# A change to a kernel

A Trainium2 kernel in Tile. Each change is traced through the code before it is run; then its result is given, and at the end why.

## The inputs

From the reference program:

~~~python
D_MODEL = 1024
BATCH = 1
SEQ = 1024
DEPTH = 1
HEAD_DIM = 64
SWA_HEADS = 8
SWA_KV_HEADS = 2
SWA_WINDOW = 128
DSA_HEADS = 8
DSA_KV_RANK = 128
IDX_HEADS = 8
IDX_DIM = 64
IDX_TOPK_MAX = 256
DSA_QBLOCK = 128
REL_BUCKETS = 32
REL_MAX_DIST = 128
N_SELF_HEADS = SWA_HEADS + DSA_HEADS
MEM_LEN = 256
MEM_HEADS = 4
MEM_HEAD_DIM = D_MODEL // MEM_HEADS
D_FF = 4 * D_MODEL
DN_ALPHA = (2.0 * DEPTH) ** 0.25
DN_BETA = (8.0 * DEPTH) ** -0.25
LN_EPS = 1e-5
NEG_INF = -1e30
IN_SPLITS = (SWA_HEADS * HEAD_DIM,
             SWA_KV_HEADS * HEAD_DIM,
             SWA_KV_HEADS * HEAD_DIM,
             DSA_HEADS * HEAD_DIM,
             DSA_KV_RANK,
             IDX_HEADS * IDX_DIM,
             IDX_DIM,
             IDX_HEADS)
D_IN = sum(IN_SPLITS)
MIX_WIDTH = (SWA_HEADS + DSA_HEADS) * HEAD_DIM
kernel_name = "hybrid_swa_sink_dsa_deepnorm_block"
~~~

The reference program's inputs, by name, type and shape:

~~~text
x: float32 [1, 1024, 1024]
mem: float32 [1, 256, 1024]
ln_emb_g: float32 [1024]
ln_emb_b: float32 [1024]
w_in: float32 [1, 1024, 1992]
b_in: float32 [1, 1992]
swa_sinks: float32 [1, 8]
dsa_kv_norm_g: float32 [1, 128]
dsa_w_uk: float32 [1, 8, 128, 64]
dsa_w_uv: float32 [1, 8, 128, 64]
idx_k_ln_g: float32 [1, 64]
idx_k_ln_b: float32 [1, 64]
rel_bias: float32 [32, 16]
w_o: float32 [1, 1024, 1024]
b_o: float32 [1, 1024]
ln1_g: float32 [1, 1024]
ln1_b: float32 [1, 1024]
xa_wq: float32 [1, 1024, 1024]
xa_bq: float32 [1, 1024]
xa_wkv: float32 [1, 1024, 2048]
xa_bkv: float32 [1, 2048]
xa_wo: float32 [1, 1024, 1024]
xa_bo: float32 [1, 1024]
ln2_g: float32 [1, 1024]
ln2_b: float32 [1, 1024]
w_up: float32 [1, 1024, 4096]
b_up: float32 [1, 4096]
w_down: float32 [1, 4096, 1024]
b_down: float32 [1, 1024]
ln3_g: float32 [1, 1024]
ln3_b: float32 [1, 1024]
~~~

## The kernel

This version passes the check below. Parts that the changes do not touch are left out, as marked.

~~~python
import math
from contextlib import ExitStack
from functools import partial
import concourse.bass as bass
import concourse.tile as tile
from concourse import mybir
from concourse._compat import with_exitstack
from concourse.masks import make_identity
F32 = mybir.dt.float32
F32R = mybir.dt.float32r
BF = mybir.dt.bfloat16
I32 = mybir.dt.int32
U16 = mybir.dt.uint16
I16 = mybir.dt.int16
AF = mybir.ActivationFunctionType
OP = mybir.AluOpType
AX = mybir.AxisListType
T, D, M = 1024, 1024, 256
P = 128
KT = D // P
NB = T // P
H = 8
TOPK = 256
EPS = 1e-5
NEG = -1e30
ALPHA = 2.0 ** 0.25
BUCKETS = 32
NOSYNC = mybir.DependencyInfo(mybir.DependencyClass.NoSync, mybir.DependencyReason.DATA)
@with_exitstack
def kernel_body(ctx: ExitStack, tc: tile.TileContext, x, mem, ln_emb_g, ln_emb_b, w_in, b_in,
# ... lines 31 to 34 left out
    PE, ACT, DVE, POOL, SP = nc.tensor, nc.scalar, nc.vector, nc.gpsimd, nc.sync
# ... lines 36 to 38 left out
    def pool(name, bufs=1, **kw):
        return ctx.enter_context(tc.tile_pool(name=name, bufs=bufs, **kw))
    def sub_pool(name, side=None):
        st = ExitStack()
        kw = {} if side is None else {"side": side}
        return st, st.enter_context(tc.tile_pool(name=name, bufs=1, reuse_waits="tile", **kw))
    pers = pool("pers")
    dram = pool("dram", space=bass.MemoryType.DRAM)
    def psum_pool(name):
        st = ExitStack()
        return st, st.enter_context(tc.tile_pool(name=name, bufs=1, space=bass.MemoryType.PSUM, reuse_waits="tile"))
    pst, psum = psum_pool("psa")
    def f(ap):
        return ap.bitcast(F32)
    turn = {}
    def place(pl, names, shape, dt=F32):
        i = turn[names] = turn.get(names, -1) + 1
        tag = names[i % len(names)]
        return pl.tile(shape, dt, name=tag, tag=tag, bufs=4 if tag in ("wh", "wl", "wr") else 1)
    WH, WL, WR = ("wh",), ("wl",), ("wr",)
    FB, LT = ("fb0", "fb1"), ("lt0", "lt1")
    def row_src(v, off, n, parts=P):
        return bass.AP(tensor=v.tensor, offset=v.offset + off, ap=[[0, parts], [1, n]])
    def rows(pl, v, off, n, tag="row", bufs=3):
        r = pl.tile([P, n], F32, name="row", tag=tag, bufs=bufs)
        SP.dma_start(r, row_src(v, off, n))
        return r
    behind = {}
    def mm(o, a, b, start, stop):
        i = PE.matmul(o, a, b, start=start, stop=stop)
        for pace in behind.get("PE", ()):
            pace(i)
        return i
    class Pace:
        def __init__(self, lead, start, rate):
            self.lead, self.at, self.rate = lead, start, rate
        def __call__(self, i):
            k = int(self.at)
            if k < len(self.lead):
                tc.add_manual_dep(i.ins, self.lead[k].ins.name, NOSYNC, reason="pace")
            self.at += self.rate
    def mm3(o, pairs, first=True, last=True):
        n = len(pairs)
        for i, (ah, al, bh, bl) in enumerate(pairs):
            mm(o, ah, bh, first and i == 0, False)
            mm(o, ah, bl, False, False)
            mm(o, al, bh, False, last and i == n - 1)
    ident = pers.tile([P, P], F32)
    make_identity(nc, ident)
    neg_half = pers.tile([P, 1], F32)
    DVE.memset(neg_half, -0.5)
    def rstd_of(pl, var, n=1, scale=1.0, out=None):
        r = pl.tile([P, n], F32, name="rstd", bufs=4) if out is None else out
        DVE.tensor_scalar(r, var, scale, EPS, op0=OP.mult, op1=OP.add)
        POOL.tensor_tensor(out=r, in0=r, in1=neg_half[:, 0:1].to_broadcast([P, n]), op=OP.pow)
        return r
    def norm_rows(pl, src, o, g, b, width):
        ch = (width + 511) // 512
        st = pl.tile([P, ch, 6], F32, name="bst", bufs=3)
        for c in range(ch):
            DVE.bn_stats(st[:, c], src[:, c * 512:min(width, c * 512 + 512)])
        mv = pl.tile([P, 2], F32, name="mv", bufs=3)
        DVE.bn_aggr(mv, st)
        r = rstd_of(pl, mv[:, 1:2])
        DVE.scalar_tensor_tensor(o, src, mv[:, 0:1], g, op0=OP.subtract, op1=OP.mult)
        DVE.scalar_tensor_tensor(o, o, r[:, 0:1], b, op0=OP.mult, op1=OP.add)
    pw = pool("pw", side="right")
    def wload(src, r0, nk, c0, nc_, hi=(ACT,), lo=(POOL,)):
        wh, wl = [], []
        step = min(nk, 1024 // nc_)
        for k in range(0, nk, step):
            h, l = (place(pw, w, [P, step, nc_], F32R) for w in (WH, WL))
            r = r0 + k * P
            for i in range(2):
                raw = place(pw, WR, [P, 512])
                if step == 1:
                    ws = slice(i * 512, i * 512 + 512)
                    SP.dma_start(raw, src[r:r + P, c0 + i * 512:c0 + i * 512 + 512])
                    hs, ls = h[:, 0, ws], l[:, 0, ws]
                else:
                    n2 = step // 2
                    raw = raw.rearrange("p (k c) -> p k c", k=n2)
                    SP.dma_start(raw, src[r + i * n2 * P:r + (i + 1) * n2 * P, c0:c0 + nc_].rearrange("(k p) c -> p k c", p=P))
                    hs, ls = h[:, i * n2:(i + 1) * n2], l[:, i * n2:(i + 1) * n2]
                e = hi[(k // step * 2 + i) % len(hi)]
                if e is POOL:
                    POOL.tensor_scalar(hs, raw, 1.0, 1.0, op0=OP.mult, op1=OP.mult)
                elif e is DVE:
                    DVE.tensor_copy(hs, raw)
                else:
                    ACT.activation(hs, raw, AF.Copy)
                lo[i % len(lo)].tensor_tensor(out=ls, in0=raw, in1=f(hs), op=OP.subtract)
            wh += [h[:, i] for i in range(step)]
            wl += [l[:, i] for i in range(step)]
        return wh, wl
    def cols(w, c0, n=P):
        return [[t[:, c0:c0 + n] for t in part] for part in w]
    NCOL = 87
    EARLY = True
    colst = pers.tile([P, NCOL], F32)
    sinkn = pers.tile([P, 8], F32)
    iwt = pers.tile([P, NB, 8], F32)
    ast, pa = sub_pool("pa")
    cT = pa.tile([P, 2, T], F32R, name="cT")
    SCO = {}
    o0 = 0
    for n in range(2, NB):
        SCO[n] = o0
        o0 += (n + 1) * P
    fst, pf = sub_pool("pf")
    NWT = 5
    def wtile(shape, dt):
        return pf.tile(shape, dt, name="wt", tag="wt", bufs=NWT)
    xst, px = sub_pool("px")
    xT = px.tile([P, KT, 2, T], F32R)
    st0, p0 = sub_pool("p0")
    kT_d = dram.tile([KT, P, M], F32)
    vwo_d = dram.tile([D, D], F32)
    va_d = dram.tile([NB, P, P], F32)
    ik_d = dram.tile([2, 64, T], F32)
    ka_d = dram.tile([2, 2, 64, T], F32)
    qa_d = dram.tile([H, 2, 64, T], F32)
    qb_d = dram.tile([H, 2, 64, T], F32)
    kb_d = dram.tile([H, 2, 64, T], F32)
    o_d = dram.tile([8, 2, P, T], F32)
    bias_d = dram.tile([2, 8, P, 384], F32)
    brow_d = dram.tile([2, 8, 384], F32)
    xin = []
    def load_x(tb):
        xi = wtile([P, D], F32) if tb < NWT else p0.tile([P, D], F32, name="xq", bufs=NB - NWT)
        SP.dma_start(xi, x[tb * P:(tb + 1) * P])
        xin.append(xi)
    for tb in range(4):
        load_x(tb)
    def column_rows(vs, c0):
        n = sum(k for _, k in vs)
        cr = p0.tile([n, P], F32, name="cr%d" % c0)
        j = 0
        for v, k in vs:
            SP.dma_start(cr[j:j + k], bass.AP(tensor=v.tensor, offset=v.offset, ap=[[P, k], [1, P]]))
            j += k
        def turn_over():
            pc = psum.tile([P, 512], F32, name="tr", bufs=3)
            PE.transpose(pc[:, :n], cr, ident[:n, :n])
            DVE.tensor_copy(colst[:, c0:c0 + n], pc[:, :n])
        return turn_over
    emb = pers.tile([P, NB, 2], F32)
    C_EG, C_EB, C_QA, C_KA, C_QB, C_IQ, C_XQ, C_XK, C_XV, C_UP = 0, 8, 16, 20, 22, 27, 31, 39, 47, 55
    column_rows(((ln_emb_g, 8), (ln_emb_b, 8)), C_EG)()
    if EARLY:
        for tb in range(4, NB):
            load_x(tb)
    def bias_rows():
        tab = p0.tile([BUCKETS, 16], F32, name="tab")
        SP.dma_start(tab, rel_bias)
        oneh = p0.tile([BUCKETS, P + 1], F32, name="oneh")
# ... lines 195 to 197 left out
        for gidx in range(2):
            pb = psum.tile([P, 512], F32, name="mm", bufs=2)
            mm(pb[:8, :P + 1], tab[:, gidx * 8:gidx * 8 + 8], oneh, True, True)
            br = p0.tile([8, 384], F32, name="br", bufs=2)
# ... lines 202 to 204 left out
            else:
                far = p0.tile([8, 1], F32, name="far")
# ... lines 207 to 211 left out
    def bias_tile(pl, gidx, h, nh, bufs=2):
        bt = pl.tile([P, nh, 256], F32, name="bt%d" % gidx, bufs=bufs)
        s = bias_d[gidx, h]
        SP.dma_start(bt, bass.AP(tensor=s.tensor, offset=s.offset + 127, ap=[[383, P], [384 * P, nh], [1, 256]]))
        return bt
    def norm_x(tb):
        st = p0.tile([P, 2, 6], F32, name="bst", bufs=3)
        for c in range(2):
            DVE.bn_stats(st[:, c], xin[tb][:, c * 512:c * 512 + 512])
        mv = p0.tile([P, 2], F32, name="mv", bufs=3)
        DVE.bn_aggr(mv, st)
        r, nm = emb[:, tb, 0:1], emb[:, tb, 1:2]
        rstd_of(p0, mv[:, 1:2], out=r)
        DVE.tensor_scalar(nm, mv[:, 0:1], r, -1.0, op0=OP.mult, op1=OP.mult)
        ACT.activation(xin[tb], xin[tb], AF.Identity, scale=r, bias=nm)
    TW = 328
    TC = ((0, 640, 128), (128, 1280, 128), (256, 1920, 72))
    btok = p0.tile([P, TW], F32)
    for d0, s0, n in TC:
        SP.dma_start(btok[:, d0:d0 + n], row_src(b_in, s0, n))
    th = p0.tile([P, KT, TW], F32R)
    tl = p0.tile([P, KT, TW], F32R)
    for k in range(0, KT, 2):
        traw = p0.tile([P, 2, TW], F32, name="traw", bufs=2)
# ... lines 236 to 238 left out
        POOL.tensor_tensor(out=tl[:, k:k + 2], in0=traw, in1=f(th[:, k:k + 2]), op=OP.subtract)
# ... lines 240 to 242 left out
    def tok_cols(tb):
        p = psum.tile([P, 512], F32, name="mm", bufs=2)
        mm3(p[:, :TW], [(xT[:, k, 0, tb * P:tb * P + P], xT[:, k, 1, tb * P:tb * P + P], th[:, k], tl[:, k])
                        for k in range(KT)])
        tk = p0.tile([P, TW], F32, name="tk", bufs=2)
        DVE.tensor_tensor(out=tk, in0=p[:, :TW], in1=btok, op=OP.add)
        SP.dma_start(va_d[tb], tk[:, 0:P])
        DVE.tensor_scalar(iwt[:, tb], tk[:, 320:328], 8.0 ** -0.5, None, op0=OP.mult)
        sq = p0.tile([P, P], F32, name="sq", bufs=2)
        ss = p0.tile([P, 1], F32, name="ss", bufs=2)
        ACT.activation(sq, tk[:, P:2 * P], AF.Square, accum_out=ss)
        r = rstd_of(p0, ss, 1, 1.0 / P)
        ci = p0.tile([P, P + 64], F32, name="ci", bufs=2)
        DVE.scalar_tensor_tensor(ci[:, 0:P], tk[:, P:2 * P], r[:, 0:1], gk, op0=OP.mult, op1=OP.mult)
        norm_rows(p0, tk[:, 256:320], ci[:, P:P + 64], gi, bi, 64)
        pt = psum.tile([P, 512], F32, name="lg", bufs=3)
# ... lines 259 to 262 left out
        DVE.tensor_tensor(out=cT[:, 1, tb * P:tb * P + P], in0=pt[:, 0:P], in1=f(h), op=OP.subtract)
        ikt = p0.tile([64, 2, P], F32R, name="ikt", bufs=2)
        ACT.activation(ikt[:, 0], pt[0:64, P:2 * P], AF.Copy)
        DVE.tensor_tensor(out=ikt[:, 1], in0=pt[0:64, P:2 * P], in1=f(ikt[:, 0]), op=OP.subtract)
        SP.dma_start(ik_d[:, :, tb * P:tb * P + P].rearrange("l p t -> p l t"), f(ikt))
    def x_half(half, xns):
        for k in range(KT):
            p = psum.tile([P, 4, P], F32, name="tr", bufs=3)
            for i in range(4):
                PE.transpose(p[:, i], xns[i][:, k * P:(k + 1) * P], ident)
            t = p0.tile([P, 512], F32, name="xt", bufs=2)
            ACT.activation(t, p.rearrange("p i q -> p (i q)"), AF.Identity, scale=colst[:, C_EG + k:C_EG + k + 1],
                           bias=colst[:, C_EB + k:C_EB + k + 1])
            h = xT[:, k, 0, half * 512:half * 512 + 512]
            DVE.tensor_copy(h, t)
            DVE.tensor_tensor(out=xT[:, k, 1, half * 512:half * 512 + 512], in0=t, in1=f(h), op=OP.subtract)
    if not EARLY:
        for tb in range(4, NB):
            load_x(tb)
    for tb in range(4):
# ... lines 283 to 285 left out
    for tb in range(4, NB):
        norm_x(tb)
    x_half(1, xin[4:])
    for tb in range(NB):
# ... lines 290 to 292 left out
    HALVES = ((0, 512), (512, 512))
    pm = pool("pm", side="right", reuse_waits="tile")
    sst, psc = sub_pool("psc", "right")
    sc = psc.tile([P, o0], F32)
    s1, p1 = sub_pool("p1", "right")
    def kdup(pl, src, *names):
        kk = [place(pl, n, [P, T], F32R) for n in names]
        for hl in range(2):
            for e in range(2):
                SP.dma_start(f(kk[hl])[e * 64:e * 64 + 64], src[hl])
        return kk
    def load_q(pl, src, bufs):
        qs = pl.tile([P, T], F32R, name="qs", bufs=bufs)
        SP.dma_start(f(qs), src.rearrange("l p t -> (l p) t"))
        return qs
    nfill = [0]
    def fill_bank():
        nfill[0] += 1
        tag = ("mm", "lg", "tr")[nfill[0] % 3] if nfill[0] > NFIRST else "mm"
        return psum.tile([P, 512], F32, name="fill", tag=tag, bufs=2 if tag == "mm" else 3)
    NFIRST = 24
    def project(wh, wl, t0, n):
        p = fill_bank()
        mm3(p[:, :n], [(wh[k], wl[k], xT[:, k, 0, t0:t0 + n], xT[:, k, 1, t0:t0 + n]) for k in range(KT)])
        return p[:, :n]
    def project_iq(w, j):
        w = cols(w, j % 2 * P)
        bias = colst[:, C_IQ + j:C_IQ + j + 1]
        qs = [p1.tile([P, 768], F32R, name="qs", bufs=4) for _ in range(2)]
# ... lines 322 to 330 left out
    def split_store(p, bias, scale, dst, t0, n):
        q = wtile([P, 512], F32)
        ACT.activation(q[:, :n], p, AF.Identity, bias=bias, scale=scale)
        hl = wtile([P, 2, 512], F32R)
        POOL.tensor_scalar(hl[:, 0, :n], q[:, :n], 1.0, 1.0, op0=OP.mult, op1=OP.mult)
        POOL.tensor_tensor(out=hl[:, 1, :n], in0=q[:, :n], in1=f(hl[:, 0, :n]), op=OP.subtract)
        for e in range(2):
            SP.dma_start(dst[e, :, :, t0:t0 + n].rearrange("l p t -> p l t"), f(hl)[e * 64:e * 64 + 64, :, :n])
    bka = pers.tile([P, 1], F32)
    DVE.tensor_scalar(bka, colst[:, C_KA:C_KA + 1], 0.125, None, op0=OP.mult)
    FW = {}
    def proj_unit(c0, nw, cs, bias, scale, dst, t0, n):
        if cs == 0 and t0 == 0:
            FW["p"] = wload(w_in, 0, KT, c0, nw, (POOL,))
        split_store(project(*cols(FW["p"], cs), t0, n), bias, scale, dst, t0, n)
    def latent_weights(t, src):
        raw = wtile([P, H, 64], F32)
        SP.dma_start(raw, src.rearrange("h c d -> c h d"))
        raw = raw.rearrange("p h d -> p (h d)")
        ACT.activation(t[:, 0], raw, AF.Copy)
        POOL.tensor_tensor(out=t[:, 1], in0=raw, in1=f(t[:, 0]), op=OP.subtract)
        return t[:, 0], t[:, 1]
    zcol = pers.tile([P, 1], F32)
    DVE.memset(zcol, 0.0)
    def lat(key, src):
        t = wtile([P, 2, H * 64], F32R) if key == "uk" else pa.tile([P, 2, H * 64], F32R, name="uv")
        FW[key] = latent_weights(t, src)
    def latent_k(j, t0, n):
        ukh, ukl = FW["uk"]
        p = fill_bank()
        mm3(p, [(ukh[:, j * P:j * P + P], ukl[:, j * P:j * P + P], cT[:, 0, t0:t0 + n], cT[:, 1, t0:t0 + n])])
        split_store(p, zcol, 0.125, kb_d[2 * j:2 * j + 2], t0, n)
    memT = [place(pm, FB, [P, 4, 2, M], F32R) for _ in range(2)]
    def mem_t(mt, g):
        mr = wtile([P, 512], F32)
        SP.dma_start(mr, mem[mt * P:(mt + 1) * P, g * 512:g * 512 + 512])
        p = psum.tile([P, 4, P], F32, name="tr", bufs=3)
        for k in range(4):
            PE.transpose(p[:, k], mr[:, k * P:(k + 1) * P], ident)
        h = memT[g][:, :, 0, mt * P:mt * P + P]
        ACT.activation(h, p, AF.Copy)
        DVE.tensor_tensor(out=memT[g][:, :, 1, mt * P:mt * P + P], in0=p, in1=f(h), op=OP.subtract)
    def mem_proj(c):
        if c % 2 == 0:
            FW["w"] = wload(xa_wkv, 0, KT, c * P, 256, (ACT, DVE) if c < KT else (ACT,), lo=(POOL, DVE) if c < KT else (POOL,))
        wh, wl = cols(FW["w"], c % 2 * P)
        p = fill_bank()
        mm3(p[:, :M], [(wh[k], wl[k], memT[k // 4][:, k % 4, 0], memT[k // 4][:, k % 4, 1]) for k in range(KT)])
        return p[:, :M]
    def mem_k(c):
        p = mem_proj(c)
        o = wtile([P, 512], F32)
        ACT.activation(o[:, :M], p, AF.Identity, bias=colst[:, C_XK + c:C_XK + c + 1])
        SP.dma_start(kT_d[c], o[:, :M])
    def mem_v(h, d):
        if d == 0:
            FW["v", h] = wtile([P, 2, 2, M], F32R)
        vt = FW["v", h]
        p = mem_proj(8 + 2 * h + d)
        bv = colst[:, C_XV + 2 * h + d:C_XV + 2 * h + d + 1]
        ACT.activation(vt[:, d, 0], p, AF.Identity, bias=bv)
        DVE.scalar_tensor_tensor(vt[:, d, 1], p, bv, f(vt[:, d, 0]), op0=OP.add, op1=OP.subtract)
    def move_v():
        FW["vt"] = place(pm, FB, [P, 2, 2, 2, M], F32R)
        for i in range(2):
            SP.dma_start(f(FW["vt"])[:, i], f(FW["v", 2 + i]))
    def mem_vo(h, nh, late=False):
        if late:
            vt = FW["vt"][:, h % 2]
            wh, wl = wload(xa_wo, h * 256, 2, nh * 512, 512, (POOL,))
        else:
            vt = FW["v", h]
            if nh == 0:
                FW["o"] = wload(xa_wo, h * 256, 2, 0, D, lo=(POOL, DVE))
            wh, wl = cols(FW["o"], nh * 512, 512)
        for mt in range(2):
            ms = slice(mt * P, mt * P + P)
            p = psum.tile([P, 512], F32, name="mm", bufs=2) if late else fill_bank()
            mm3(p, [(vt[:, d, 0, ms], vt[:, d, 1, ms], wh[d], wl[d]) for d in range(2)])
            o = place(pw, WR, [P, 512]) if late else wtile([P, 512], F32)
            ACT.activation(o, p, AF.Copy)
            SP.dma_start(vwo_d[h * 256 + mt * P:h * 256 + mt * P + P, nh * 512:nh * 512 + 512], o)
    OPEN = 6
    fill = [(proj_unit, 512, P, 0, bka, 0.125, ka_d, t0, n) for t0, n in HALVES]
    for base, col, dst in ((0, C_QA, qa_d), (768, C_QB, qb_d)):
        for j in range(4):
            fill += [(proj_unit, base + j * P, 256, j % 2 * P, colst[:, col + j:col + j + 1], 1.0, dst[2 * j:2 * j + 2], t0, n)
                     for t0, n in HALVES]
    W2 = {}
    def bias_parts(h):
        b = bias_tile(W2['p'], 1, h, 1, 1)
        bb = W2['p'].tile([P, 2, 256], F32R, name="bb", bufs=2)
        ACT.activation(bb[:, 0], b[:, 0], AF.Copy)
        POOL.tensor_tensor(out=bb[:, 1], in0=b[:, 0], in1=f(bb[:, 0]), op=OP.subtract)
        return bb
    def loads(j):
        p2 = W2["p"]
        if j % 2 == 0:
            W2["KA"] = kdup(p2, ka_d[j // 2], ("KAh",), ("KAl",))
        qa = [load_q(p2, qa_d[2 * j + e], 6) for e in range(2)]
        bt = bias_tile(p2, 0, 2 * j, 2)
        qb = [load_q(p2, qb_d[2 * j + e], 6) for e in range(2)]
        return qa, bt, qb, [bias_parts(2 * j + e) for e in range(2)]
    def open_attention():
        xst.close()
        W2["s"], W2["p"] = sub_pool("p2")
        W2[0] = loads(0)
    small = [(mem_t, mt, g) for mt in range(2) for g in range(2)] + [(lat, "uk", dsa_w_uk)]
    small += [(latent_k, j, t0, n) for j in range(4) for t0, n in HALVES] + [(lat, "uv", dsa_w_uv)]
    heavy, fill = fill, []
    light = small[:5]
    lk, mk = small[5:], [(mem_k, c) for c in range(KT)]
    light += lk + mk
    tail = light[len(light) - 0:]
    light = light[:len(light) - 0]
    n0 = 2
    done = 0
    for i, u in enumerate(heavy):
        fill.append(u)
        want = max(0, (i - n0 + 1) * len(light) // (len(heavy) - n0))
        fill += light[done:want]
        done = max(done, want)
    fill += light[done:] + tail
    for h in range(4):
        fill += [(mem_v, h, d) for d in range(2)]
        if 0 < h < 3:
            fill += [(mem_vo, h - 1, nh) for nh in range(2)]
    fill.append((move_v,))
    fill.insert(len(fill) - OPEN, (open_attention,))
    fill.reverse()
    def fill_units(n):
        for _ in range(min(n, len(fill))):
            g, *a = fill.pop()
            g(*a)
    ik = kdup(p1, ik_d, ("ikh",), ("ikl",))
    cm = p1.tile([P, P], F32, name="cm")
    DVE.memset(cm, 0.0)
    POOL.affine_select(out=cm, in_=cm, pattern=[[-1, P]], compare_op=OP.is_ge, fill=NEG, base=0, channel_multiplier=1)
    ring = [0]
    score_mm = []
    hi_k = {}
    HI = {7: (3, 0), 3: (7, 1024), 6: (4, 0), 4: (6, 896), 5: (2, 0), 2: (5, 768)}
    def halves(n, which):
        return sc.bitcast(U16)[:, which + 2 * SCO[n]:2 * (SCO[n] + (n + 1) * P):2]
    def hi_half(n):
        mate, o = HI[n]
        if (n, mate) not in hi_k:
            hi_k[n, mate] = hi_k[mate, n] = p1.tile([P, 1536], U16, name="hi_k", tag="qs", bufs=4)
        hi_k[n] = hi_k[n, mate][:, o:o + (n + 1) * P]
        return hi_k[n]
    def index_scores(j, qs):
        for e in range(2):
            h = 2 * j + e
            for n in (2, 4, 6, 3, 5, 7):
                w = (n + 1) * P
                r = p1.tile([P, 1024], F32, name="r", bufs=3)
                for c0 in range(0, w, 512):
                    cw = min(512, w - c0)
                    ring[0] += 1
                    lg = psum.tile([P, 512], F32, name="lg", tag=("lg", "tr")[ring[0] % 2], bufs=3)
                    for hl in range(2):
                        i = mm(lg[:, :cw], qs[e][:, (n - 2) * P:(n - 1) * P], ik[hl][:, c0:c0 + cw], hl == 0, hl == 1)
                    score_mm.append(i)
                    ACT.activation(r[:, c0:c0 + cw], lg[:, :cw], AF.Relu, scale=0.125)
                s = sc[:, SCO[n]:SCO[n] + w]
                iw = iwt[:, n, h:h + 1]
# ... lines 497 to 501 left out
                if h == 7:
                    POOL.tensor_scalar(hi_half(n), halves(n, 1), 1.0, 0.0, op0=OP.mult, op1=OP.add)
    ahead = None
    for j in range(4):
# ... lines 506 to 512 left out
    SIGN = (NB - 2, NB - 1)
    NQ = NB - 2
    cnt0 = p1.tile([P, NQ], F32)
    neg = p1.tile([P, NQ], F32)
    neg_i = p1.tile([P, NQ], I32)
    pos_i = p1.tile([P, NQ], I32)
    flip = p1.tile([P, 2, NQ], F32)
    T_hi = p1.tile([P, NQ], I32)
    h16 = p1.tile([P, NQ], F32)
    base = p1.tile([P, NQ], F32)
    need = p1.tile([P, NQ], F32)
    t_lo = p1.tile([P, NQ], F32)
    thr = p1.tile([P, NQ], I32)
    junk = {e: p1.tile([P, 1024], BF, name="junk" + e, tag="r", bufs=3) for e in "va"}
    lo_k = {}
    for tag, bufs, ns in (("ikh", 1, (7, 6)), ("ikl", 1, (5, 4, 3)), ("qs", 4, (2,))):
        t = p1.tile([P, sum(n + 1 for n in ns) * P], U16, name="lo_k", tag=tag, bufs=bufs)
# ... lines 530 to 533 left out
    def srow(n):
        return sc[:, SCO[n]:SCO[n] + (n + 1) * P]
    def hi_f(n):
        return hi_k[n].bitcast(BF)
    def count(key, c, o, op=OP.is_ge):
        DVE.tensor_scalar(junk["v"][:, :key.shape[-1]], key, c, None, op0=op, op1=OP.add, accum_out=o)
    def sign_sum(key, c, o):
        ACT.activation(junk["a"][:, :key.shape[-1]], key, AF.Sign, bias=c, accum_out=o)
    class Chain:
        def __init__(self, blocks, sign):
            self.b, self.sign, self.k = blocks, sign, len(blocks)
            self.nm = str(blocks[0])
            self.s = slice(blocks[0] - 2, blocks[0] - 2 + self.k)
        def small(self, nm, dt=F32):
            return p1.tile([P, self.k], dt, name=nm + self.nm, bufs=2)
        def counts(self, keys, c):
            n = self.small("n")
            for i, q in enumerate(self.b):
                (sign_sum if self.sign else count)(keys(q), c[:, i:i + 1], n[:, i:i + 1])
            return n
        def start_hi(self):
            self.c = self.small("c", I32)
            DVE.tensor_scalar(self.c, neg_i[:, self.s], (1 << 30) | (-(1 << 31) if self.sign else 0), None, op0=OP.bitwise_xor)
# ... lines 557 to 571 left out
        def start_lo(self):
            self.c = self.small("e")
            DVE.memset(self.c, 0.5 - (1 << 15) if self.sign else float(1 << 15))
            if self.sign:
                DVE.tensor_scalar(need[:, self.s], need[:, self.s], 2.0, -float((self.b[0] + 1) * P), op0=OP.mult, op1=OP.add)
# ... lines 577 to 614 left out
        DVE.tensor_tensor(out=cn, in0=cnt0.bitcast(I32)[:, ch.s], in1=neg_i[:, ch.s], op=OP.bitwise_and)
        DVE.tensor_tensor(out=base[:, ch.s], in0=base[:, ch.s], in1=f(cn), op=OP.max)
# ... lines 617 to 621 left out
    lo = p1.tile([P, NQ], F32)
    DVE.tensor_tensor(out=lo, in0=t_lo, in1=flip[:, 0], op=OP.mult)
    DVE.tensor_tensor(out=thr, in0=lo, in1=flip[:, 1], op=OP.add)
    DVE.tensor_tensor(out=thr, in0=thr, in1=T_hi, op=OP.bitwise_or)
    ngt = p1.tile([P, NQ], F32)
    for n in range(2, NB):
        count(lo_k[n], t_lo[:, n - 2:n - 1], ngt[:, n - 2:n - 1], OP.is_gt)
    DVE.tensor_tensor(out=ngt, in0=ngt, in1=base, op=OP.add)
    DVE.tensor_scalar(ngt, ngt, -float(TOPK), -NEG, op0=OP.add, op1=OP.mult)
    for n in range(2, NB):
# ... lines 632 to 634 left out
        e, pre, le = (p1.tile([P, 1024], F32, name="r", bufs=3) for _ in range(3))
# ... lines 636 to 639 left out
        DVE.tensor_tensor(out=s, in0=e[:, :w], in1=le[:, :w], op=OP.add)
# ... lines 641 to 647 left out
    LATE = dict(zip(((0, 1), (0, 2), (1, 1), (1, 2)), ((2, 0), (2, 1), (3, 0), (3, 1))))
    MIX_ORDER = (0, 2, 1, 3)
    def mix_tile(half, k, hi, lo, eng, part=range(2), spare=None):
        for i in part:
            raw = [place(pw, WR, [P, 512]) for _ in range(2)] if spare is None else place(spare, LT, [P, 2, 512])
            raw = [raw[i] if spare is None else raw[:, i] for i in range(2)]
            for hl in range(2):
                for e in range(2):
                    SP.dma_start(raw[hl][e * 64:e * 64 + 64], o_d[2 * k + i, e, hl * 64:hl * 64 + 64, half * 512:half * 512 + 512])
            eng.tensor_tensor(out=raw[0], in0=raw[0], in1=raw[1], op=OP.add)
            ACT.activation(hi[:, i], raw[0], AF.Copy)
            eng.tensor_tensor(out=lo[:, i], in0=raw[0], in1=f(hi[:, i]), op=OP.subtract)
        mx[half, k] = (hi, lo)
    def parts(t):
        return t[:, :, 0], t[:, :, 1]
    def split_probs(PT, pt):
        ACT.activation(PT[0], pt, AF.Copy)
        DVE.tensor_tensor(out=PT[1], in0=pt, in1=f(PT[0]), op=OP.subtract)
    def window_values(g):
        v = p2.tile([P, NB, P], F32R, name="VA", bufs=1)
        vraw = wtile([P, NB, 64], F32)
        SP.dma_start(vraw, va_d[:, :, g * 64:g * 64 + 64].rearrange("n p d -> p n d"))
        ACT.activation(v[:, :, 0:64], vraw, AF.Copy)
        POOL.tensor_tensor(out=v[:, :, 64:P], in0=vraw, in1=f(v[:, :, 0:64]), op=OP.subtract)
        return v
    def swa_unit(j, n2, KA, VA, qs, bt):
        pe_ = wtile([P, 2, 2, 260], F32)
        sm = p2.tile([P, 3, 4], F32, name="sm", bufs=8)
        PT = pq.tile([P, 2, 2, 2, 2, P], F32R, name="PT", bufs=4)
        pv = psum.tile([P, 2, 2, P], F32, name="mm", bufs=2)
        for b in range(2):
            n = 2 * n2 + b
            lg = psum.tile([P, 2, 256], F32, name="lg", bufs=3)
            k0, s0 = (max(n - 1, 0) * P, 0 if n else P)
            w = 256 - s0
            for e in range(2):
                for hl in range(2):
                    mm(lg[:, e, s0:256], qs[e][:, n * P:n * P + P], KA[hl][:, k0:k0 + w], hl == 0, hl == 1)
            POOL.tensor_copy(pe_[:, b, :, 256], sinkn[:, 2 * j:2 * j + 2])
            for e in range(2):
                h = 2 * j + e
                i = 2 * b + e
                DVE.tensor_tensor_reduce(out=pe_[:, b, e, s0:256], in0=lg[:, e, s0:256], in1=bt[:, e, s0:], scale=-1.0,
                                         scalar=sinkn[:, h:h + 1], op0=OP.add, op1=OP.min, accum_out=sm[:, 0, i:i + 1])
                ACT.activation(pe_[:, b, e, s0:257], pe_[:, b, e, s0:257], AF.Exp, bias=sm[:, 0, i:i + 1], scale=-1.0,
                               accum_out=sm[:, 1, i:i + 1])
            DVE.reciprocal(sm[:, 2, 2 * b:2 * b + 2], sm[:, 1, 2 * b:2 * b + 2])
            for e in range(2):
                i = 2 * b + e
                POOL.tensor_scalar(pe_[:, b, e, s0:256], pe_[:, b, e, s0:256], sm[:, 2, i:i + 1], 1.0, op0=OP.mult, op1=OP.mult)
            sts = [1] if n == 0 else [0, 1]
            a = sts[0]
            pt = psum.tile([P, 2, 2, P], F32, name="tr", bufs=3)
            for s in sts:
                for e in range(2):
                    PE.transpose(pt[:, s, e], pe_[:, b, e, s * P:s * P + P], ident)
            split_probs((PT[:, 0, b, a:], PT[:, 1, b, a:]), pt[:, a:])
            for s in sts:
                for hl in range(2):
                    mm(pv[:, b], VA[:, n - 1 + s], PT[:, hl, b, s], s == a and hl == 0, s == 1 and hl == 1)
        o = p2.tile([P, 2, 256], F32, name="o", bufs=2)
        ACT.activation(o.rearrange("p e (b q) -> p b e q", b=2), pv, AF.Copy)
        SP.dma_start(o_d[j, :, :, n2 * 256:n2 * 256 + 256].rearrange("e p t -> p e t"), o)
    uvh, uvl = FW["uv"]
    def values(h0):
        vv = p2.tile([P, NB, 4, P], F32R, name="VV", bufs=1)
        us = slice(h0 * 64, h0 * 64 + 256)
        for s in range(0, NB, 2):
            p = psum.tile([P, 2, 256], F32, name="mm", bufs=2)
            for i in range(2):
                ts_ = slice((s + i) * P, (s + i) * P + P)
                mm3(p[:, i], [(cT[:, 0, ts_], cT[:, 1, ts_], uvh[:, us], uvl[:, us])])
            p_h = p.rearrange("p s (h d) -> p s h d", h=4)
            ACT.activation(vv[:, s:s + 2, :, 0:64], p_h, AF.Copy)
            DVE.tensor_tensor(out=vv[:, s:s + 2, :, 64:P], in0=p_h, in1=f(vv[:, s:s + 2, :, 0:64]), op=OP.subtract)
        return vv
    ident_r = p2.tile([P, P], F32R, name="ident_r")
    DVE.tensor_copy(ident_r, ident)
    none = p2.tile([P, 256], BF, name="none")
    DVE.memset(none, 0.0)
    def dsa_unit(h, n2, kk, qs, bb, VV):
        j, e = divmod(h, 2)
        ns = 2 * n2 + 2
        PT = [pq.tile([P, 2, 4, 2, P], F32R, name="PT", bufs=4) for _ in range((ns + 3) // 4)]
        for b in range(2):
            n = 2 * n2 + b
            w = (n + 1) * P
            wn = min(w, 256)
            pe_ = wtile([P, 1040], F32)
            sm = p2.tile([P, 12], F32, name="sm", bufs=8)
            mask = srow(n) if n >= 2 else none[:, :w]
            for c0 in range(0, w, 512):
                cw = min(512, w - c0)
                ce = c0 + cw
                lg = psum.tile([P, 512], F32, name="lg", bufs=3)
                b0 = max(c0, w - wn)
                near = b0 < ce
                for hl in range(2):
                    mm(lg[:, :cw], qs[:, n * P:n * P + P], kk[hl][:, c0:ce], hl == 0, hl == 1 and not near)
                if near:
                    for hl in range(2):
                        mm(lg[:, b0 - c0:cw], ident_r, bb[:, hl, 256 - w + b0:256 - w + ce], False, hl == 1)
                DVE.tensor_tensor_reduce(out=pe_[:, c0:ce], in0=lg[:, :cw], in1=mask[:, c0:ce], scale=-1.0,
                                         scalar=sm[:, 0:1] if c0 else 3e38, op0=OP.add, op1=OP.min,
                                         accum_out=sm[:, 1:2] if ce == w else sm[:, 0:1])
            ACT.activation(pe_[:, :w], pe_[:, :w], AF.Exp, bias=sm[:, 1:2], scale=-1.0, accum_out=sm[:, 2:3])
            DVE.reciprocal(sm[:, 3:4], sm[:, 2:3])
            POOL.tensor_scalar(pe_[:, :w], pe_[:, :w], sm[:, 3:4], 1.0, op0=OP.mult, op1=OP.mult)
            for q in range((n + 4) // 4):
                m = min(4, n + 1 - 4 * q)
                pt = psum.tile([P, 4, P], F32, name="tr", bufs=3)
# ... lines 759 to 761 left out
        pv = psum.tile([P, 2, P], F32, name="mm", bufs=2)
        for s in range(ns):
            for hl in range(2):
                q, i = divmod(s, 4)
                if s < ns - 1:
                    mm(pv, VV[:, s, h % 4], PT[q][:, hl, i], s == 0 and hl == 0, False)
                else:
                    mm(pv[:, 1], VV[:, s, h % 4], PT[q][:, hl, i, 1], False, hl == 1)
        o = p2.tile([P, 256], F32, name="od", bufs=1)
        DVE.tensor_copy(o, pv.rearrange("p b q -> p (b q)"))
        SP.dma_start(o_d[4 + j, e, :, n2 * 256:n2 * 256 + 256], o)
    for j in range(4):
        if j % 2 == 0:
            VV = values(2 * j)
            VA = window_values(j // 2)
        qa, bt, qb, bbs = W2.pop(j) if j in W2 else loads(j)
        kk = [kdup(pw, kb_d[h], WH, WL) for h in (2 * j, 2 * j + 1)]
        if j == 2:
            for k in (0, 2):
                mix_tile(0, k, *parts(place(pm, FB, [P, 2, 2, 512], F32R)), POOL)
        for n2 in range(NB // 2):
            if j == 3 and n2 == 3:
                mix_tile(0, 1, *(place(pw, w, [P, 2, 512], F32R) for w in (WH, WL)), POOL)
                w_ready = [wload(w_o, k * 256, 2, 0, 512) for k in MIX_ORDER[:1]]
            swa_unit(j, n2, W2["KA"], VA, qa, bt)
            for e in range(2):
                dsa_unit(2 * j + e, n2, kk[e], qb[e], bbs[e], VV)
            if (j, n2) in LATE:
                mem_vo(*LATE[j, n2], True)
    W2["s"].close()
    fst.close()
    srt.close()
# ... lines 794 to 799 left out
    xr = [pr.tile([P, D], F32, name=f"xr{i}") for i in range(NB)]
    ROW = ("row0", "row1", "row2")
    MM, TR = tuple("b%d" % i for i in range(6)), ("b6", "b7")
    BIG = {**{"a%d" % i: pact for i in range(12)}, "fb0": pm, "fb1": pm}
    def vec(v, names=ROW):
        r = place(pr, names, [P, D])
        SP.dma_start(r, row_src(v, 0, D))
        return r
    def big(tag, shape=(P, 2, 2, 512), dt=F32R):
        return BIG[tag].tile(list(shape), dt, name=tag, tag=tag)
    def bank(names, shape=(P, 512)):
        return place(psum, names, list(shape))
    def proj_tok(act, src, half, order=range(4), ready=(), beside=(), rows_last=False):
        ready, beside = list(ready), list(beside)
        for nh in range(2):
            ps = [bank(MM) for _ in range(4)]
            def part(i, k, w):
                ts_ = slice(i * P, i * P + P)
                mm3(ps[i], [(act[k][0][:, kk, ts_], act[k][1][:, kk, ts_], w[0][kk], w[1][kk]) for kk in range(2)],
                    k == order[0], k == order[-1])
            def add(i):
                xs = xr[half * 4 + i][:, nh * 512:nh * 512 + 512]
                DVE.tensor_tensor(out=xs, in0=ps[i], in1=xs, op=OP.add)
            w = {}
            for k in order:
                w[k] = ready.pop(0) if ready else wload(src, k * 256, 2, nh * 512, 512)
                if not (nh and rows_last):
                    for i in range(4):
                        part(i, k, w[k])
                if beside:
                    beside.pop(0)()
            if nh and rows_last:
                for i, ks in ((0, order[:3]), (1, order[:3]), (0, order[3:]), (1, order[3:]), (2, order), (3, order)):
                    for k in ks:
# ... lines 834 to 839 left out
    def ln_block(tb, g, b, banks=TR):
        norm_rows(pr, xr[tb], xr[tb], g, b, D)
        for q in range(2):
            p = bank(banks, (P, 4, P))
            for k in range(4):
                PE.transpose(p[:, k], xr[tb][:, (q * 4 + k) * P:(q * 4 + k + 1) * P], ident)
            yield p
    def residual_bias(tb, row):
        DVE.scalar_tensor_tensor(xr[tb], xr[tb], ALPHA, row, op0=OP.mult, op1=OP.add)
    def ln_half(half, g, b, dst):
        for i in range(4):
            ts_ = slice(i * P, i * P + P)
            for q, p in enumerate(ln_block(half * 4 + i, g, b)):
                h, l = dst[q]
                ACT.activation(h[:, :, ts_], p, AF.Copy)
                DVE.tensor_tensor(out=l[:, :, ts_], in0=p, in1=f(h[:, :, ts_]), op=OP.subtract)
    def split_pair(*tags):
        return [big(t, (P, 4, 512)) for t in tags]
    mix_tile(0, 3, *parts(big("a0")), DVE, spare=pr)
    ag, ab, bo = vec(ln_emb_g), vec(ln_emb_b), vec(b_o, LT)
    DVE.tensor_scalar(ag, ag, ALPHA, None, op0=OP.mult)
    DVE.scalar_tensor_tensor(ab, ab, ALPHA, bo, op0=OP.mult, op1=OP.add)
    def residual(half):
        for tb in range(half * 4, half * 4 + 4):
            SP.dma_start(xr[tb], x[tb * P:(tb + 1) * P])
            ACT.activation(xr[tb], xr[tb], AF.Identity, scale=emb[:, tb, 0:1], bias=emb[:, tb, 1:2])
            DVE.tensor_tensor(out=xr[tb], in0=xr[tb], in1=ag, op=OP.mult)
            DVE.tensor_tensor(out=xr[tb], in0=xr[tb], in1=ab, op=OP.add)
# ... lines 868 to 882 left out
    def cross_attention(half, h, PT):
# ... lines 884 to 892 left out
        raw = place(pw, WR, [P, 2, 256])
# ... lines 894 to 896 left out
        POOL.tensor_tensor(out=kl, in0=raw, in1=f(kh), op=OP.subtract)
        for t2 in range(2):
# ... lines 899 to 902 left out
            sm = pr.tile([P, 3, 2], F32, name="sm3", bufs=3)
# ... lines 904 to 920 left out
    X = {}
# ... lines 922 to 944 left out
    NF = 16
    NPRE = 4
    ff_d = dram.tile([2 * NF, P, T], F32)
    def split(hl, raw, lo):
        ACT.activation(hl[:, 0], raw, AF.Copy)
        lo.tensor_tensor(out=hl[:, 1], in0=raw, in1=f(hl[:, 0]), op=OP.subtract)
    def up_operand(names, raw):
        w = place(pw, names, [P, 2, 4, P], F32R)
        split(w, raw, POOL)
        return w
    def up_product(p, w, x):
        mm3(p, [(w[:, 0, k], w[:, 1, k], x[0][:, k], x[1][:, k]) for k in range(4)])
    def relu_sq(c, src, col):
        ACT.activation(c, src, AF.Relu, bias=colst[:, C_UP + col:C_UP + col + 1])
        ACT.activation(c, c, AF.Square)
    def keep(p):
        o = place(pw, WR, [P, 512])
        ACT.activation(o, p, AF.Copy)
        return o
    p1s = []
    def up_first(j):
        raw = place(pr, ROW[1:2], [P, 2, 4, P])
# ... lines 967 to 975 left out
        def rest():
            p = bank(MM + TR)
            up_product(p, ab[1], X["21"])
            c = place(pw, WL, [P, 512])
            DVE.tensor_tensor(out=c, in0=p, in1=p1, op=OP.add)
            relu_sq(c, c, 2 * j)
            SP.dma_start(ff_d[2 * j, :, 0:512], c)
        return p1, rest
    early = []
    for half in range(2):
        PT = [big(t) for t in ("fb0", "fb1", "a3", "a4")]
# ... lines 987 to 997 left out
    def load_up(j):
        raw = []
        for h in range(2):
            r = place(pr, ("row2", "row0", "row1"), [P, 4, 256])
            SP.dma_start(r, w_up[h * 512:h * 512 + 512, j * 256:j * 256 + 256].rearrange("(k p) c -> p k c", p=P))
            raw.append(r)
        return raw
    ahead = [load_up(0)]
    early.append(up_first(0))
    for j in range(1, NPRE):
        early.append(up_first(j))
        early[j - 1][1]()
    early[-1][1]()
    for j in range(NF):
        if j == 6:
            bdn = place(pw, WL, [P, D])
            SP.dma_start(bdn, row_src(b_down, 0, D))
            for tb in range(NB):
                residual_bias(tb, bdn)
        raw = ahead.pop(0) if ahead else load_up(j)
# ... lines 1018 to 1020 left out
        def add(o, a, b, op=OP.add):
            DVE.tensor_tensor(out=o, in0=a, in1=b, op=op)
        def times(w, n):
            p = bank(MM + TR)
            up_product(p, op(w), X[n])
            return p
        C = [place(pr, LT, [P, 2, 512]) for _ in range(2)]
# ... lines 1028 to 1048 left out
        SP.dma_start(ff_d[2 * j + 1], C[1])
    g3, b3 = vec(ln3_g, ROW[:1]), vec(ln3_b, ROW[1:2])
    free = ["a5", "a6", "a3", "a4", "a7", "a8", "fb0", "a10", "a1", "a2", "a9", "a0", "fb1", "a11"]
    HALF = (MM[:4], MM[4:] + TR)
    def finish(tb):
        t = place(pr, LT, [P, D])
        st = pr.tile([P, 2, 6], F32, name="bst", bufs=3)
        for c in range(2):
            DVE.bn_stats(st[:, c], xr[tb][:, c * 512:c * 512 + 512])
        mv = pr.tile([P, 2], F32, name="mv", bufs=3)
        DVE.bn_aggr(mv, st)
        r = rstd_of(pr, mv[:, 1:2])
        nm = pr.tile([P, 1], F32, name="nm", bufs=3)
        DVE.tensor_scalar(nm, mv[:, 0:1], r[:, 0:1], -1.0, op0=OP.mult, op1=OP.mult)
        for c in range(2):
            cs = slice(c * 512, c * 512 + 512)
            ACT.activation(t[:, cs], xr[tb][:, cs], AF.Identity, scale=r[:, 0:1], bias=nm[:, 0:1])
            DVE.tensor_tensor(out=t[:, cs], in0=t[:, cs], in1=g3[:, cs], op=OP.mult)
            (DVE if tb == NB - 1 else POOL).tensor_tensor(out=t[:, cs], in0=t[:, cs], in1=b3[:, cs], op=OP.add)
            SP.dma_start(out[tb * P:(tb + 1) * P, cs], t[:, cs])
    def out_add(p, tb, d, op=OP.add):
        xs = xr[tb][:, d * 512:d * 512 + 512]
        DVE.tensor_tensor(out=xs, in0=xs, in1=p, op=op)
    def ff_part(r, i):
        return ff_d[r:r + 4, :, i * 512:i * 512 + 512].rearrange("k p t -> p k t")
    def wd_part(r, i):
        return w_down[r * P:r * P + 512, i * 512:i * 512 + 512].rearrange("(k p) c -> p k c", p=P)
    nlo = [0]
    def lo_engine():
        nlo[0] += 1
        return POOL if nlo[0] % 5 < NLO else DVE
    NLO = 2
    LDN = 1
    NCH = 3
    nst = 0
    A, B = OP.add, OP.subtract
    for c in range(NCH):
        R = {}
        for names in (("A21", "A11", "B12", "B11"), ("A12", "A22", "B21", "B22")):
# ... lines 1088 to 1090 left out
            for n in range(0, 4, LDN):
                for nm in names:
                    i, k = int(nm[1]) - 1, int(nm[2]) - 1
                    src = ff_part(c * 8 + k * 4, i) if nm[0] == "A" else wd_part(c * 8 + i * 4, k)
                    SP.dma_start(R[nm][0][:, n:n + LDN], src[:, n:n + LDN])
        tag = free.pop(0)
        R["AZ"] = big(tag, (P, 4, 512), F32), tag
        for sums, a, b, outs, done in (
# ... lines 1099 to 1105 left out
            ps = [psum.tile([P, 512], F32, name=t, tag=t) for t in HALF[nst % 2]]
            nst += 1
            for n in range(4):
# ... lines 1109 to 1111 left out
                for nm, w in ((a, WH), (b, WL)):
                    t = place(pw, w, [P, 2, 512], F32R)
                    split(t, R[nm][0][:, n], lo_engine())
                    ab.append(t)
                for i in range(4):
                    ts_ = slice(i * P, i * P + P)
                    mm3(ps[i], [(ab[0][:, 0, ts_], ab[0][:, 1, ts_], ab[1][:, 0], ab[1][:, 1])], n == 0, n == 3)
            for i in range(4):
# ... lines 1120 to 1122 left out
    RS = range(NCH * 8, 2 * NF, 4)
    def plain(src, h, l):
        for n in range(4):
            raw = place(pw, WR, [P, 512])
            SP.dma_start(raw, src[:, n])
            ACT.activation(h[n], raw, AF.Copy)
            lo_engine().tensor_tensor(out=l[n], in0=raw, in1=f(h[n]), op=OP.subtract)
        return h, l
    def in_slots(src):
        t = split_pair(free.pop(0), free.pop(0))
        return plain(src, *([v[:, n] for n in range(4)] for v in t))
# ... lines 1134 to 1142 left out
    ps = [[psum.tile([P, 512], F32, name=t, tag=t) for t in ts] for ts in HALF[::1 if nst % 2 == 0 else -1]]
    def plain_mm(p, A, B, i, first, last):
        ts_ = slice(i * P, i * P + P)
        mm3(p, [(A[0][n][:, ts_], A[1][n][:, ts_], B[0][n], B[1][n]) for n in range(4)], first, last)
# ... lines 1147 to 1155 left out
    for i in range(4):
        for d in range(2):
            p = psum.tile([P, 512], F32, name="po", tag=HALF[nst % 2 ^ d][i])
# ... lines 1159 to 1163 left out
_INS = ['x', 'mem', 'ln_emb_g', 'ln_emb_b', 'w_in', 'b_in', 'swa_sinks', 'dsa_kv_norm_g', 'dsa_w_uk', 'dsa_w_uv',
        'idx_k_ln_g', 'idx_k_ln_b', 'rel_bias', 'w_o', 'b_o', 'ln1_g', 'ln1_b', 'xa_wq', 'xa_bq', 'xa_wkv', 'xa_bkv',
        'xa_wo', 'xa_bo', 'ln2_g', 'ln2_b', 'w_up', 'b_up', 'w_down', 'b_down', 'ln3_g', 'ln3_b']
_OUTS = [((1, 1024, 1024), 'float32')]
def _bucket_rows():
    import numpy as np
    n = np.concatenate([np.arange(P)[::-1], [P]])
    nf = np.maximum(n, 1).astype(np.float32)
    ex = BUCKETS // 2
    big = ex + (np.log(nf / np.float32(ex)) / np.float32(math.log(128 / ex)) * (BUCKETS - ex)).astype(np.int32)
    b = np.where(n < ex, n, np.minimum(big, BUCKETS - 1))
    return (np.arange(BUCKETS)[:, None] == b[None]).astype(np.float32)
def _build(nc, arrays, inputs, **kw):
    import numpy as _np
    args = []
    named = [(n, inputs[n]) for n in _INS] + [("bucket_rows", _bucket_rows())]
    for name, v in named:
        a = _np.ascontiguousarray(v)
        arrays[f"in_{name}_dram"] = a
        args.append(nc.dram_tensor(f"in_{name}_dram", a.shape, mybir.dt.from_np(a.dtype), kind="ExternalInput").ap())
    for i, (shape, dtype) in enumerate(_OUTS):
        args.append(nc.dram_tensor(f"out_{i}_dram", shape, mybir.dt.from_np(_np.dtype(dtype)), kind="ExternalOutput").ap())
    with tile.TileContext(nc, schedule_with_timeline_sim=True) as tc:
        kernel_body(tc, *args, **kw)
def kernel(**inputs):
    import concourse.bacc as _bacc
    from concourse.bass_utils import run_bass_kernel_spmd as _run
    nc = _bacc.Bacc("TRN2", target_bir_lowering=False, num_devices=1)
    arrays = {}
    _build(nc, arrays, inputs)
    r = _run(nc, [arrays], core_ids=[0])
    return r.results[0]["out_0_dram"]
~~~

## The check

Each version is built for the chip and then run in the instruction-level simulator with its race detector on. The run must end, and the outputs must be finite and agree with the reference within bounds. A version can fail by a data race, a semaphore race, a deadlock, NaN or inf, wrong values, a read of memory that it has not written, or a refusal by the build. The simulator fills memory that was never written with NaN and refuses most reads of bytes that still belong to an earlier tile. Tile gives a tile its slot at its first write; tiles of one tag take their slots in the order in which the code first writes them, while other ready work may be reordered; a deadlock over slots is found when the kernel is built. The race detector takes semaphore waits and drains, with what follows from them, as order. Queue order serves between TensorE's matmuls and transposes, except in the row-tile case below; on another engine it does not order a compute instruction's write after an earlier compute instruction's read, whatever the distance. It also counts as data races, when nothing orders them, two engines on one PSUM bank and 32-partition quadrant, reads included; two matmuls from different row tiles of one tiling mode into one bank and quadrant; and two Pool instructions in which different Q7 cores both read or both write the same 16 partitions, the cores being counted from each operand's start partition. A wait on an engine's compute instruction covers its earlier compute instructions. Most reads of SBUF or PSUM bytes last written under another tensor's name are refused, padding included.

## Change 1, to the kernel above

~~~diff
--- before.py
+++ after.py
@@ -103,6 +103,7 @@
         DVE.scalar_tensor_tensor(o, src, mv[:, 0:1], g, op0=OP.subtract, op1=OP.mult)
         DVE.scalar_tensor_tensor(o, o, r[:, 0:1], b, op0=OP.mult, op1=OP.add)
     pw = pool("pw", side="right")
+    last_load = []
     def wload(src, r0, nk, c0, nc_, hi=(ACT,), lo=(POOL,)):
         wh, wl = [], []
         step = min(nk, 1024 // nc_)
@@ -118,7 +119,7 @@
                 else:
                     n2 = step // 2
                     raw = raw.rearrange("p (k c) -> p k c", k=n2)
-                    SP.dma_start(raw, src[r + i * n2 * P:r + (i + 1) * n2 * P, c0:c0 + nc_].rearrange("(k p) c -> p k c", p=P))
+                    last_load[:] = [SP.dma_start(raw, src[r + i * n2 * P:r + (i + 1) * n2 * P, c0:c0 + nc_].rearrange("(k p) c -> p k c", p=P))]
                     hs, ls = h[:, i * n2:(i + 1) * n2], l[:, i * n2:(i + 1) * n2]
                 e = hi[(k // step * 2 + i) % len(hi)]
                 if e is POOL:
@@ -410,7 +411,6 @@
             o = place(pw, WR, [P, 512]) if late else wtile([P, 512], F32)
             ACT.activation(o, p, AF.Copy)
             SP.dma_start(vwo_d[h * 256 + mt * P:h * 256 + mt * P + P, nh * 512:nh * 512 + 512], o)
-    OPEN = 6
     fill = [(proj_unit, 512, P, 0, bka, 0.125, ka_d, t0, n) for t0, n in HALVES]
     for base, col, dst in ((0, C_QA, qa_d), (768, C_QB, qb_d)):
         for j in range(4):
@@ -434,15 +434,29 @@
     def open_attention():
         xst.close()
         W2["s"], W2["p"] = sub_pool("p2")
-        W2[0] = loads(0)
+    def first_loads(i):
+        with tc.issue_after(last_load[0].ins):
+            first_loads_of(i)
+    def first_loads_of(i):
+        if i == 0:
+            W2["KA"] = kdup(W2["p"], ka_d[0], ("KAh",), ("KAl",))
+        elif i < 3:
+            qa.append(load_q(W2["p"], qa_d[i - 1], 6))
+            if i == 2:
+                W2["bt"] = bias_tile(W2["p"], 0, 0, 2)
+        elif i < 5:
+            qb.append(load_q(W2["p"], qb_d[i - 3], 6))
+        else:
+            W2[0] = qa, W2["bt"], qb, [bias_parts(e) for e in range(2)]
+    qa, qb = [], []
     small = [(mem_t, mt, g) for mt in range(2) for g in range(2)] + [(lat, "uk", dsa_w_uk)]
     small += [(latent_k, j, t0, n) for j in range(4) for t0, n in HALVES] + [(lat, "uv", dsa_w_uv)]
     heavy, fill = fill, []
     light = small[:5]
     lk, mk = small[5:], [(mem_k, c) for c in range(KT)]
     light += lk + mk
-    tail = light[len(light) - 0:]
-    light = light[:len(light) - 0]
+    tail = light[len(light) - 4:]
+    light = light[:len(light) - 4]
     n0 = 2
     done = 0
     for i, u in enumerate(heavy):
@@ -456,7 +470,9 @@
         if 0 < h < 3:
             fill += [(mem_vo, h - 1, nh) for nh in range(2)]
     fill.append((move_v,))
-    fill.insert(len(fill) - OPEN, (open_attention,))
+    late_units = [(open_attention,)] + [(first_loads, i) for i in range(6)]
+    for at, u in zip((13,11,10,9,8,6,5,), late_units):
+        fill.insert(len(fill) - at, u)
     fill.reverse()
     def fill_units(n):
         for _ in range(min(n, len(fill))):
@@ -779,8 +795,8 @@
         if j == 2:
             for k in (0, 2):
                 mix_tile(0, k, *parts(place(pm, FB, [P, 2, 2, 512], F32R)), POOL)
-        for n2 in range(NB // 2):
-            if j == 3 and n2 == 3:
+        for i, n2 in enumerate({0: (0,1,2,3), 3: (2,0,1,3)}.get(j, range(NB // 2))):
+            if j == 3 and i == 2:
                 mix_tile(0, 1, *(place(pw, w, [P, 2, 512], F32R) for w in (WH, WL)), POOL)
                 w_ready = [wload(w_o, k * 256, 2, 0, 512) for k in MIX_ORDER[:1]]
             swa_unit(j, n2, W2["KA"], VA, qa, bt)
~~~

### Trace

1. The hunks, in order.
   - `wload` gains `last_load`, which records the newest SP load in the `step > 1` branch.
   - `OPEN` goes. `loads(0)` is split into six units, `first_loads(0..5)`, under `tc.issue_after`. They use p2 tags KAh, KAl, qs, bt0, bt1 and bb.
   - `tail` takes four `mem_k` units out of the interleave.
   - The insert at 6 from the end becomes seven inserts at 13, 11, 10, 9, 8, 6 and 5.
   - The attention loop takes n2 in the order (2,0,1,3) when j is 3, and the hoisted `mix_tile(0, 1, ...)` with its `wload` is tested on `i == 2` instead of `n2 == 3`.

2. `last_load`: is it filled before `last_load[0]` is read? The recording branch runs when `step` is not 1. `mem_proj` calls `wload(xa_wkv, 0, KT, c * P, 256, ...)`, so step = min(8, 1024 // 256) = 4 and that branch is taken. The first `first_loads` follows `mem_v(0,0)`, whose c = 8 is even and so loads. The list then holds one earlier SP instruction. The edges added by `issue_after` lead back to an instruction already traced on the same engine, so they cannot close a cycle on their own.

3. Insert positions. From the end the units are: move_v 1, v(3,1) 2, v(3,0) 3, vo(1,1) 4, vo(1,0) 5, v(2,1) 6, v(2,0) 7, vo(0,1) 8, vo(0,0) 9, v(1,1) 10, v(1,0) 11, v(0,1) 12, v(0,0) 13.
   - `open_attention` goes before v(0,0).
   - Loads 0, 1, 2, 3, 4 and 5 go before v(1,0), v(1,1), vo(0,0), vo(0,1), v(2,1) and vo(1,0).
   - Each insert lies nearer the end than the one before it, so the earlier distances stay true and the order is open, 0, 1, ..., 5.

4. Does `xst.close()`, now seven units earlier, come before a reader of `xT`? The printed reader in the fill is `project`, called by `proj_unit`, and every heavy unit precedes `light[done:] + tail`. The units after the opening read `memT`, `FW["v", h]` and weights. `project_iq` and the `fill_units` calls sit in lines left out, so their position against the opening cannot be read; no finding rests on them.

5. The names of the split loads. `W2["KA"]` is set by load 0 from `ka_d[0]`, the same plane as `ka_d[j // 2]` for j = 0. Loads 1 and 2 append `qa_d[0]` and `qa_d[1]`; load 2 also makes bt; loads 3 and 4 append `qb_d[0]` and `qb_d[1]`; load 5 stores `W2[0]` with two `bias_parts`. The order of first writes is that of the old `loads(0)`: KA, qa, qa, bt, qb, qb, bb. Four of the six qs slots are used. `qa, qb = [], []` stands before any unit is run by `fill_units`, and the main loop rebinds the names only through `W2.pop(0)`. The producers of `ka_d`, `qa_d` and `qb_d` are heavy units, traced earlier. That closes the split.

6. The interleave with 18 light units: want = (i − 1) * 18 // 16. At i = 2 it is 1; at i = 9 it is 9; at i = 15 it is 15; at i = 17 it is 18. `mem_k(0)` has light index 14, so it loads its weights after heavy unit 15, while the pair loaded at i = 14 stays in use to i = 17. That is two `wh` tiles each, four in all, and `wh` has bufs=4. `mem_k(2)` comes after unit 17, when the heavy pair has had its last reader. The tail starts at c = 4, which is even and so loads its own `FW["w"]`. Among these printed users the slots suffice.

7. The attention loop. For j = 3, `enumerate` gives (i, n2) = (0,2), (1,0), (2,1), (3,3). The test `if j == 3 and i == 2:` stands above `swa_unit(j, n2, ...)`. When `mix_tile(0, 1, ...)` is traced, the finished units of j = 3 are therefore n2 = 2 and n2 = 0 only. Does it need n2 = 1?

8. Its reads: `SP.dma_start(raw[hl][e * 64:e * 64 + 64], o_d[2 * k + i, e, hl * 64:hl * 64 + 64, half * 512:half * 512 + 512])`. With half = 0, k = 1 and i in (0, 1), it reads planes `o_d[2]` and `o_d[3]`, columns 0 to 511, for both e and both hl.

9. The writers of those bytes: `SP.dma_start(o_d[j, :, :, n2 * 256:n2 * 256 + 256].rearrange("e p t -> p e t"), o)` in `swa_unit`. Plane 2 is complete after j = 2, which keeps the order 0..3. Plane 3 is written only at j = 3: n2 = 2 wrote columns 512 to 767 and n2 = 0 wrote 0 to 255. Columns 256 to 511 belong to n2 = 1, which runs after the read in the same trip i = 2. `dsa_unit` writes `o_d[4 + j, ...]`, planes 4 to 7, so it does not fill the gap.

10. Could scheduling rescue the read? Tile derives dependencies from the order in which accesses are traced. The read comes first and the write of n2 = 1 second, so the pair becomes a write after a read: the store is made to wait for the load. `o_d` is a single dram tile, and no printed line fills it beforehand. Half of each row read from `o_d[3]`, 256 of 512 columns, is therefore memory never written, on every schedule. In the old loop the test `n2 == 3` put the mix after n2 = 0, 1 and 2, which covered columns 0 to 767.

11. Other effects of the reorder. The `LATE` keys have j = 0 and 1 only, so no late unit is lost. The tiles `mix_tile(0, 0)` and `mix_tile(0, 2)`, taken at j = 2, read planes 0, 1, 4 and 5, complete after j = 1. `mix_tile(0, 3)` comes after the loop. Only k = 1 is cut short.

12. Ranking. The fault of steps 7 to 10 is certain. The load brings in NaN fill from unwritten DRAM; should it not be refused at the read, the NaN would pass through `eng.tensor_tensor(... op=OP.add)` into the mix operand and the output, so E is the neighbouring label. No data race is expected, since Tile orders the later store after the load. The forecast is a read of memory never written.

Verdict before the run: it reads memory that it has not written, or goes out of bounds (chance of passing: 3 in 100).

### Result

The version produced NaN or inf.

~~~text
NonfiniteError: o_d_98 has 16384 nan elements, 50%
~~~

## Trying a fix

Steps 7 to 10 found it. One load of `mix_tile(0, 1, ...)` takes 64 rows by 512 columns of `o_d_98`, so 16384 NaN elements, 50%, match the missing columns 256 to 511. The mix must follow n2 = 0 and 1; moving the test keeps the new order.

~~~diff
--- before.py
+++ after.py
@@ -797,5 +797,5 @@
                 mix_tile(0, k, *parts(place(pm, FB, [P, 2, 2, 512], F32R)), POOL)
         for i, n2 in enumerate({0: (0,1,2,3), 3: (2,0,1,3)}.get(j, range(NB // 2))):
-            if j == 3 and i == 2:
+            if j == 3 and i == 3:
                 mix_tile(0, 1, *(place(pw, w, [P, 2, 512], F32R) for w in (WH, WL)), POOL)
                 w_ready = [wload(w_o, k * 256, 2, 0, 512) for k in MIX_ORDER[:1]]
~~~

At i = 3 the finished units of j = 3 are n2 = 2, 0 and 1, so `o_d[3]` holds columns 0 to 767 and the mix reads only 0 to 511. The mix again comes before the last unit, as in the passing kernel: two `wh` tiles for `kk`, one for the mix and one for `wload` fit bufs=4. The remaining risk is a slot deadlock or another fault from the earlier opening of p2 or from `issue_after`, in part resting on left-out lines; it looks small. Chance of passing: 90 in 100.

The patched version passed the check.

The run confirms that the moved test cures the fault, and no second one showed. The patched version was not run on a chip. The patch adds no order beyond the need, but gives up the mix's place one unit earlier: only the last unit of j = 3 follows it in the trace, as before the change. No other printed place needs mending. The split loads, the `tail` and the inserts passed together and were not tested singly.

## Why change 1 failed

Tile takes its dependencies from the order in which accesses are traced: a load traced before the store that fills its bytes gets no wait for it. In the kernel before the change, ascending n2 and the test `n2 == 3` put every store of the loaded columns ahead of the mix. A chip would be harmed: for columns 256 to 511 of plane 3 the mix would take stale DRAM bytes instead of the attention output of n2 = 1.

The trace in hindsight. Steps 7 to 10 decided it. Step 12's "The forecast is a read of memory never written" names the event, but the run reported it as NaN, found in `o_d` itself: the label that the step had set second. Step 5's "only through `W2.pop(0)`" is too narrow: for j above 0 the same line takes `W2.pop(j)` or `loads(j)`, which does no harm here. The insert positions, the 18 light units and the `wh` count of four recount correctly. Step 4 left the place of `project_iq` and the `fill_units` calls open because those lines are left out. The patched version passed with the split loads, the `tail` and the inserts unchanged, so those doubts are settled for the simulator only.

To carry over. When a loop is reordered and a reader placed inside it is keyed to a trip index or a block number, list which blocks have been traced before the reader and compare their columns with every column it loads.
